# A change to a kernel

A Trainium2 kernel in Tile for eight cores. Each change is traced through the code before it is run; then its result is given, and at the end why.

## The inputs

From the reference program:

~~~python
D_MODEL = 1024
BATCH = 1
SEQ = 1024
DEPTH = 1
MIX_WIDTH = D_MODEL
RET_HEADS = 4
RET_DK = MIX_WIDTH // (2 * RET_HEADS)
RET_DV = MIX_WIDTH // (2 * RET_HEADS)
RET_WIDTH = RET_HEADS * RET_DV
RET_CHUNK = 128
DIFF_HEADS = 4
DIFF_DQK = MIX_WIDTH // (4 * DIFF_HEADS)
DIFF_DV = 2 * DIFF_DQK
DIFF_WIDTH = DIFF_HEADS * DIFF_DV
Q_BLOCK = 128
IN_SPLITS = [RET_HEADS * RET_DK, RET_HEADS * RET_DK, RET_WIDTH, RET_WIDTH,
             DIFF_HEADS * 2 * DIFF_DQK, DIFF_HEADS * 2 * DIFF_DQK, DIFF_WIDTH]
IN_COLS = sum(IN_SPLITS)
IN_OFFSETS = [int(o) for o in np.cumsum(IN_SPLITS)[:-1]]
PEER_HEADS = 8
PEER_TOPK = 16
N_KEYS = 128
N_EXPERTS = N_KEYS * N_KEYS
PEER_DQ = 256
PEER_TOKEN_BLOCK = 128
RMS_EPS = 1e-6
NEG_INF = -1e30
kernel_name = "hybrid_retnet_diffattn_peer"
_drawn_inputs = setup_float32
def setup_float32(seed: int = 0) -> dict:
    key = jax.random.key(0)
    ks = jax.random.split(key, 13)
    f = jnp.float32
    x = jax.random.normal(ks[0], (BATCH, SEQ, D_MODEL), f)
    norm_mix_g = 1.0 + 0.02 * jax.random.normal(ks[1], (DEPTH, D_MODEL), f)
    w_in = jax.random.normal(ks[2], (DEPTH, D_MODEL, IN_COLS), f) * D_MODEL ** -0.5
    diff_lambda = 0.1 * jax.random.normal(ks[3], (DEPTH, 4, DIFF_DQK), f)
    diff_subln_g = 1.0 + 0.02 * jax.random.normal(ks[4], (DEPTH, DIFF_DV), f)
    w_out = jax.random.normal(ks[5], (DEPTH, MIX_WIDTH, D_MODEL), f) * MIX_WIDTH ** -0.5
    norm_ffn_g = 1.0 + 0.02 * jax.random.normal(ks[6], (DEPTH, D_MODEL), f)
    peer_wq = jax.random.normal(ks[7], (DEPTH, D_MODEL, PEER_HEADS * PEER_DQ), f) * D_MODEL ** -0.5
    peer_subkeys = jax.random.normal(ks[8], (DEPTH, PEER_HEADS, 2, N_KEYS, PEER_DQ // 2), f) * (PEER_DQ // 2) ** -0.5
    peer_u = jax.random.normal(ks[9], (DEPTH, N_EXPERTS, D_MODEL), f) * D_MODEL ** -0.5
    peer_v = jax.random.normal(ks[10], (DEPTH, N_EXPERTS, D_MODEL), f) * PEER_TOPK ** -0.5
    final_norm_g = 1.0 + 0.02 * jax.random.normal(ks[11], (D_MODEL,), f)
    return {"x": x, "norm_mix_g": norm_mix_g, "w_in": w_in, "diff_lambda": diff_lambda,
            "diff_subln_g": diff_subln_g, "w_out": w_out, "norm_ffn_g": norm_ffn_g,
            "peer_wq": peer_wq, "peer_subkeys": peer_subkeys, "peer_u": peer_u,
            "peer_v": peer_v, "final_norm_g": final_norm_g}
def setup_float32(seed=0):
    import zlib
    import numpy as np
    out = dict(_drawn_inputs(seed))
    spreads = {}
    factors = {'diff_lambda': 7.069, 'diff_subln_g': 4.006, 'norm_ffn_g': 9.808, 'final_norm_g': 8.041}
    for name, (base, spread) in spreads.items():
        noise = np.random.default_rng([zlib.crc32(name.encode()), seed]).standard_normal(out[name].shape)
        drawn = base * np.exp(spread * noise) if base else spread * noise
        out[name] = __import__('jax').numpy.asarray(drawn.astype(out[name].dtype))
    for name, factor in factors.items():
        out[name] = (out[name] * factor).astype(out[name].dtype)
    return out
def setup_inputs():
    return {k: jnp.asarray(v).astype(jnp.bfloat16) for k, v in setup_float32(0).items()}
~~~

## The kernel

This version passes the check below. Parts that the changes do not touch are left out, as marked.

~~~python
from contextlib import ExitStack
import numpy as np
import ml_dtypes
import concourse.bass as bass
import concourse.tile as tile
from concourse import mybir
from concourse.replica_groups import get_hbm_peer
F32 = mybir.dt.float32
F16 = mybir.dt.float16
BF = mybir.dt.bfloat16
U16 = mybir.dt.uint16
OP = mybir.AluOpType
AF = mybir.ActivationFunctionType
AX = mybir.AxisListType
# ... lines 15 to 21 left out
def _tables():
    r = np.arange(128)
    m = np.arange(128)
    dmask = np.zeros((8, 128, 2, 4, 128), np.float64)
# ... lines 26 to 28 left out
    for c in range(8):
# ... lines 30 to 34 left out
        for u in range(2):
            for d in range(4):
                dist = 256 * d + qoff[None, :] - koff[u][:, None]
                dmask[c, :, u, 3 - d, :] = np.where(dist >= 0, np.exp(lg * np.maximum(dist, 0)), 0.0) * 128.0 ** -0.5
            causal[c, :, u, :] = np.where(qoff[:, None] >= koff[u][None, :], 0.0, -1e30)
            causT[c, :, u, :] = causal[c, :, u, :].T
# ... lines 41 to 45 left out
    return dict(
        dmask=dmask.astype(np.float16),
# ... lines 48 to 53 left out
        ones=np.ones((128, 128), np.float16),
        idf=np.eye(128).astype(np.float16),
        idb=np.eye(128).astype(ml_dtypes.bfloat16),
# ... lines 57 to 59 left out
def kernel(tc, ins, outs):
    nc = tc.nc
    tab = {k: nc.inline_tensor(np.ascontiguousarray(v), name="tab_" + k) for k, v in _tables().items()}
    x, w_in, w_out, wq = ins["x"], ins["w_in"], ins["w_out"], ins["peer_wq"]
    out = outs[0]
    ET = mybir.EngineType
    spid = nc.sync.snap(nc.sync.partition_id())
    spar = nc.sync.snap(spid % 2)
    shead = nc.sync.snap(spid // 2)
    V, S, G, T = nc.vector, nc.scalar, nc.gpsimd, nc.tensor
    K = 1024
# ... lines 71 to 75 left out
    with ExitStack() as es:
        cst = es.enter_context(tc.sbuf_pool(name="cst", bufs=1))
        big = es.enter_context(tc.sbuf_pool(name="big", bufs=1))
        sm = es.enter_context(tc.sbuf_pool(name="sm", bufs=3))
        ph = ExitStack()
        pools = [ph.enter_context(tc.psum_pool(name="psA1", bufs=3)), ph.enter_context(tc.psum_pool(name="psB1", bufs=2))]
        def bt(shape, dt, off, name):
            return big.tile(shape, dt, offset=int(off), name=name)
        def pa(shape, dt, name):
            return pools[0].tile(shape, dt, name=name, tag="a")
        def pb(shape, dt, name):
            return pools[1].tile(shape, dt, name=name, tag="b")
        idf = cst.tile([128, 128], F16, name="idf")
        idb = cst.tile([128, 128], BF, name="idb")
        gmix = cst.tile([128, 8], BF, name="gmix")
        gffn = cst.tile([128, 8], BF, name="gffn")
        xt = [bt([128, 2, 1024], BF, (96 + 4 * q) * K, f"x{q}") for q in range(2)]
        xv = x[0].rearrange("(i e two r) d -> e two r i d", e=2, two=2, r=64)
        def load_x(hf):
            for e in range(2):
                nc.sync.dma_start(
                    out=xt[hf][64 * e:64 * e + 64, :, :],
                    in_=xv[e, bass.ds(spar, 1), :, 2 * hf:2 * hf + 2, :].rearrange("o r i d -> (o r) i d"))
        win = {s: bt([128, 8, 128], BF, (112 + 2 * z) * K, f"win{s}") for z, s in enumerate((1, 5, 0, 4))}
        wvg = bt([128, 8, 3, 128], BF, 120 * K, "wvg")
        wv = w_in[0].rearrange("(k p) (s h c) -> s p k h c", p=128, s=7, h=4)
        wdst = {s: win[s][:] for s in (1, 5, 0, 4)}
        for z, s in enumerate((2, 6, 3)):
# ... lines 104 to 121 stand in the diff
        qB = bt([128, 512], F16, 134 * K, "qB")
        for t in kA + [qA]:
            G.memset(t[64:128, :], 0.0)
        for t in kB + [qB]:
            G.memset(t[0:64, :], 0.0)
        G.memset(qA[64:65, :], 1.0)
        G.memset(qB[0:1, :], 1.0)
        for u in range(2):
            G.memset(kA[u][96:97, :], 1.0)
            G.memset(kB[u][32:33, :], 1.0)
        negh = cst.tile([128, 16], F32, name="negh")
        G.memset(negh[:], -0.5)
        vv = [bt([128, 4, 2, 130], F16, 138 * K + 2304 * u, f"vv{u}") for u in range(2)]
        G.memset(vv[0][:, :, :, 128:130], 1.0)
        nmw = [[bt([128, 128], F16, 183 * K + 1024 + 256 * (4 * z + i), f"nmw{z}{i}") for i in range(4)] for z in range(2)]
        for z in range(2):
            for i in range(4):
                G.memset(nmw[z][i][:], 0.0)
        for u in range(2):
            kpsrc = tab["kpos"][bass.ds(spid, 1), u, :, :].rearrange("o p j -> (o p) j")
            nc.sync.dma_start(out=kA[u][64:65, :], in_=kpsrc)
# ... lines 143 to 155 stand in the diff
            G.tensor_tensor(out=dst, in0=dst, in1=negh[0:n, 0:dst.shape[1]], op=OP.pow)
        ss4 = cst.tile([128, 4], F32, name="ss4")
        rs4 = cst.tile([128, 4], F32, name="rs4")
        rs4h = cst.tile([128, 4], F32, name="rs4h")
        xT = bt([128, 8, 512], F16, 145 * K, "xT")
        rB = bt([128, 512], F32, 165 * K, "rB")
        wz = bt([128, 512], BF, 155 * K, "wz")
        V.memset(wz[:], 0.0)
        def warm(n):
            ps = pa([128, 512], F32, "warm")
            for _ in range(n):
                T.matmul(ps[:], wz[:, 0:128], wz[:], start=True, stop=True)
        def xpose(hf):
            for z in range(2):
                ps = (pb if hf == 0 else pa)([128, 4, 2, 128], BF, f"pt{hf}{z}")
                for k in range(4):
                    for j in range(2):
# ... lines 173 to 180 stand in the diff
        def norm_sq(js):
# ... lines 182 to 188 stand in the diff
        def norms():
            V.tensor_scalar(out=rs4[:], in0=ss4[:], scalar1=1.0 / 1024, scalar2=1e-6, op0=OP.mult, op1=OP.add)
# ... lines 191 to 218 stand in the diff
        def proj_vg(b):
            ps = pb([128, 384], F32, "pp")
            for kt in range(8):
                T.matmul(ps[:], xT[:, kt, b * 128:(b + 1) * 128], wvg[:, kt, :, :].rearrange("p s c -> p (s c)"), start=kt == 0, stop=kt == 7)
            vlast = S.activation(out=vv[0][:, b, :, 0:128], in_=ps[:, 0:256].rearrange("p (s c) -> p s c", s=2), func=AF.Copy, scale=rs4[:, b:b + 1])
            th = sm.tile([128, 128], F32, name="th", bufs=2)
            rg = sm.tile([128, 128], F32, name="rg", bufs=2)
            S.activation(out=th[:], in_=ps[:, 256:384], func=AF.Tanh, scale=rs4h[:, b:b + 1])
            V.tensor_scalar(out=rg[:], in0=ps[:, 256:384], scalar1=rs4[:, b:b + 1], scalar2=None, op0=OP.mult)
            V.scalar_tensor_tensor(out=sil[:, b, :], in0=th[:], scalar=1.0, in1=rg[:], op0=OP.add, op1=OP.mult)
            return vlast
        ysend = bt([128, 8, 2, 64], F16, 161 * K, "ysend")
        yrecv = bt([128, 2, 8, 64], F16, 163 * K, "yrecv")
        nlam = cst.tile([128, 1], F32, name="nlam")
        gsf = cst.tile([128, 128], F32, name="gsf")
        PT, smk = {}, {}
        halves = ((qA, kA, 96), (qB, kB, 32))
        def blk(i):
            return slice(i * 128, (i + 1) * 128)
        psS = {}
        def att_s(i, z):
            n = i + 1
            q_, k_, row = halves[z]
            ps = psS[i, z] = pa([128, 2, 512], F32, "psS")
            for u in range(2):
                if i:
                    T.matmul(ps[:, u, 0:i * 128], q_[:, blk(i)], k_[u][:, 0:i * 128], start=True, stop=True)
                T.matmul(ps[:, u, blk(i)], q_[:, blk(i)], k_[u][:, blk(i)], start=True, stop=False)
                T.matmul(ps[:, u, blk(i)], idb[:], causal[:, 0, u, :], start=False, stop=True)
            with nc.allow_low_precision("row max rounded to fp16"):
                V.tensor_reduce(out=nmw[z][i][:, row:row + 1], in_=ps[:, :, 0:n * 128], axis=AX.XY, op=OP.max, negate=True)
        def att_p(i, z):
            q_, k_, row = halves[z]
            pn = psS[i, z][:, 0, 0:128]
            T.matmul(pn, nmw[z][i][:], idf[:], start=True, stop=True)
            S.activation(out=q_[row:row + 1, blk(i)], in_=psS[i, z][row:row + 1, 0, 0:128], func=AF.Copy)
        def att_t(i, z):
            n = i + 1
            q_, k_, row = halves[z]
            ps = pa([128, 2, 4, 128], F32, "psT")
            for u in range(2):
                for kb in range(n):
                    T.matmul(ps[:, u, kb, :], k_[u][:, blk(kb)], q_[:, blk(i)], start=True, stop=kb != i)
                    if kb == i:
                        T.matmul(ps[:, u, kb, :], idb[:], causal[:, 1, u, :], start=False, stop=True)
            PT[i, z] = bt([128, 2, 4, 128], F16, (96 + 4 * i + 2 * z) * K, f"PT{i}{z}")
            S.activation(out=PT[i, z][:, :, 0:n, :], in_=ps[:, :, 0:n, :], func=AF.Exp)
# ... lines 266 to 327 stand in the diff
            for kt in range(8):
                T.transpose(pt[:, kt, :], un[e1][:, kt * 128:(kt + 1) * 128], idb[:])
            eng = eng or ("a" if e1 % 2 else "v")
            if eng == "a":
                S.activation(out=uT[e1][:], in_=pt[:], func=AF.Copy)
            else:
                V.tensor_copy(out=uT[e1][:], in_=pt[:])
        with tc.manual_schedule(engines={ET.PE}):
            warm(9)
            norm_sq((0, 1))
            xpose(0)
            xpose(1)
# ... lines 340 to 354 stand in the diff
        blk8 = cst.tile([128, 128], F32, name="blk8")
        blk4 = cst.tile([64, 64], F32, name="blk4")
        rep4 = cst.tile([4, 64], BF, name="rep4")
# ... lines 358 to 371 stand in the diff
            skn = bt([128, 16, 128], BF, 88 * K, "skn")
# ... lines 373 to 388 stand in the diff
                    peer = get_hbm_peer(arm.pa)
                    for (d, s_), sem in zip(remote[:3], cc.sems):
# ... lines 391 to 412 stand in the diff
            nc.sync.dma_start(out=blk8[:], in_=tab["blk8"][:, :])
            nc.sync.dma_start(out=blk4[:], in_=tab["blk4"][:, :])
# ... lines 415 to 482 stand in the diff
        for e1 in range(4):
            load_v(e1)
        def skpose():
            for q in range(2):
                pt = pb([128, 8, 128], BF, "pu")
                for kt in range(8):
# ... lines 489 to 522 stand in the diff
            Sc = bt([128, 16, 128], F32, 152 * K, "Sc")
            def q_mm(g):
                ps = pb([128, 4, 128], F32, "pq")
                for j in range(4):
                    hs = g * 4 + j
                    for kt in range(8):
                        T.matmul(ps[:, j, :], wqs[:, kt, hs * 128:(hs + 1) * 128], xnT[:, kt, :], start=kt == 0, stop=kt == 7)
                V.tensor_copy(out=qT[:, g * 4:g * 4 + 4, :], in_=ps[:])
            def s_mm(g):
                ps2 = pb([128, 4, 128], F32, "pq")
                for j in range(4):
                    hs = g * 4 + j
                    T.matmul(ps2[:, j, :], qT[:, hs, :], skT[:, hs, :], start=True, stop=True)
                S.activation(out=Sc[:, g * 4:g * 4 + 4, :], in_=ps2[:], func=AF.Copy)
            q_mm(0)
            x2T = bt([128, 8, 128], F16, 176 * K, "x2T")
            pgf = pb([128, 128], F32, "pgf")
            T.matmul(pgf[:], rep8[:], g8[:], start=True, stop=True)
            V.tensor_copy(out=gfp[:], in_=pgf[:])
            pgf4 = pb([64, 256], F32, "pgf4")
            T.matmul(pgf4[:], rep4[:], g4[:], start=True, stop=True)
            V.tensor_copy(out=gfp4[:], in_=pgf4[:])
            pxt = pb([128, 8, 128], F16, "pxt")
            for kt in range(8):
                T.transpose(pxt[:, kt, :], x2h[:, kt * 128:(kt + 1) * 128], idf[:])
            S.activation(out=x2T[:], in_=pxt[:], func=AF.Copy)
# ... lines 549 to 554 stand in the diff
            nc.sync.dma_start(out=iotax[:], in_=tab["iotax"][:, :, :])
            vals = bt([128, 16, 16], F32, 180 * K, "vals")
            idxs = cst.tile([128, 16, 16], U16, name="idxs")
            cand = bt([128, 8, NCAND], F32, 181 * K, "cand")
            ctop = cst.tile([128, 8, 16], F32, name="ctop")
            cpos = cst.tile([128, 8, 16], U16, name="cpos")
            W3 = cst.tile([128, 3, 8, 16], F16, name="W3")
            WT = cst.tile([128, 3, 128], F16, name="WT")
            def topk():
                for hs in range(16):
                    S2 = sm.tile([128, 128], F32, name="S2", bufs=2)
                    V.max(out=vals[:, hs, 0:8], in_=Sc[:, hs, :])
                    V.match_replace(out=S2[:], in_to_replace=vals[:, hs, 0:8], in_values=Sc[:, hs, :], imm_value=BIGNEG)
# ... lines 568 to 570 left out
                idf16 = sm.tile([128, 16, 16], F16, name="idf16", bufs=1)
# ... lines 572 to 574 left out
                for (a0, a1) in ((0, 1), (1, 2), (2, 3), (3, 4), (4, 5), (5, 8), (8, 16)):
                    n, na = SEG[a0], a1 - a0
                    o = int(START[a0])
                    V.tensor_tensor(
                        out=cand[:, :, o:o + n * na].rearrange("p h (a n) -> p h a n", a=na),
                        in0=vh[:, :, 0, a0:a1].unsqueeze(3).to_broadcast([128, 8, na, n]),
                        in1=vh[:, :, 1, 0:n].unsqueeze(2).to_broadcast([128, 8, na, n]),
                        op=OP.add)
                for h in range(8):
                    c2 = sm.tile([128, NCAND], F32, name="c2", bufs=2)
# ... lines 585 to 589 left out
                ce = sm.tile([128, 8, 16], F32, name="ce", bufs=1)
                V.tensor_tensor(out=ce[:], in0=ctop[:], in1=ctop[:, :, 0:1].to_broadcast([128, 8, 16]), op=OP.subtract)
                S.activation(out=ce[:], in_=ce[:], func=AF.Exp)
                csum = sm.tile([128, 8], F32, name="csum", bufs=1)
                V.tensor_reduce(out=csum[:], in_=ce[:], axis=AX.X, op=OP.add)
                crec = sm.tile([128, 8], F32, name="crec", bufs=1)
                V.reciprocal(out=crec[:], in_=csum[:])
                V.tensor_tensor(out=W3[:, 0, :, :], in0=ce[:], in1=crec[:].unsqueeze(2).to_broadcast([128, 8, 16]), op=OP.mult)
                pf = sm.tile([128, 8, 16], F16, name="pf", bufs=1)
                V.tensor_copy(out=pf[:], in_=cpos[:])
                d1 = sm.tile([128, 8, 15], F16, name="d1", bufs=1)
                V.tensor_tensor(out=d1[:], in0=ih[:, :, 0, 1:16], in1=ih[:, :, 0, 0:15], op=OP.subtract)
# ... lines 602 to 606 left out
                bsum = sm.tile([128, 8, 16], F16, name="bsum", bufs=1)
                isum = sm.tile([128, 8, 16], F16, name="isum", bufs=1)
                def b4(ap, n):
                    return ap.unsqueeze(1).to_broadcast([128, 8, n, 16])
                with nc.allow_low_precision("small exact integers"):
                    V.tensor_tensor(out=ge[:, :, 0:15, :], in0=pf[:].unsqueeze(2).to_broadcast([128, 8, 15, 16]), in1=b4(startx, 15), op=OP.is_ge)
                    V.tensor_tensor(out=tmp[:, :, 0:15, :], in0=ge[:, :, 0:15, :], in1=b4(dstartx, 15), op=OP.mult)
                    V.tensor_reduce(out=bsum[:], in_=tmp[:, :, 0:15, :].rearrange("p h a k -> p h k a"), axis=AX.X, op=OP.add)
                    V.tensor_tensor(out=bsum[:], in0=pf[:], in1=bsum[:], op=OP.subtract)
                    V.tensor_tensor(out=tmp[:, :, 0:15, :], in0=ge[:, :, 0:15, :], in1=d1[:].unsqueeze(3).to_broadcast([128, 8, 15, 16]), op=OP.mult)
                    V.tensor_reduce(out=isum[:], in_=tmp[:, :, 0:15, :].rearrange("p h a k -> p h k a"), axis=AX.X, op=OP.add)
                    V.tensor_tensor(out=W3[:, 1, :, :], in0=isum[:], in1=ih[:, :, 0, 0:1].to_broadcast([128, 8, 16]), op=OP.add)
                    V.tensor_tensor(out=ge[:], in0=bsum[:].unsqueeze(2).to_broadcast([128, 8, 16, 16]), in1=b4(iota16, 16), op=OP.is_equal)
                    V.tensor_tensor(out=tmp[:], in0=ge[:], in1=ih[:, :, 1, :].unsqueeze(3).to_broadcast([128, 8, 16, 16]), op=OP.mult)
                    V.tensor_reduce(out=W3[:, 2, :, :], in_=tmp[:].rearrange("p h a k -> p h k a"), axis=AX.X, op=OP.add)
            def wpose():
                ptw = pb([128, 3, 128], F16, "ptw")
                for q in range(3):
                    T.transpose(ptw[:, q, :], W3[:, q, :, :].rearrange("p h k -> p (h k)"), idf[:])
                V.tensor_copy(out=WT[:], in_=ptw[:])
            act = bt([128, 8, 16, 128], F16, 112 * K, "act")
            def u_mm(e1):
                for hf in range(2):
                    ps = pa([128, 512], F32, "pact")
                    for kt in range(8):
                        T.matmul(ps[:], uT[e1][:, kt, :], xall[:, :, kt, hf * 64:(hf + 1) * 64], start=kt == 0, stop=kt == 7)
# ... lines 633 to 661 left out
            def g_send(i):
                cc = cc_[0]
                inc = cc.remote_dma_broadcast_einops(gdst[i][:], gs[i][:], remote_sem=cc.sems[i], rearrange="R p S e t -> S p R e t")
# ... lines 665 to 669 left out
            def v_mm(i):
# ... lines 671 to 679 left out
                for db in range(8):
                    single = last and db >= 6
                    if db % 2 == 0 or single:
                        po = pa([128, 2, 128], F32, "pv")
# ... lines 684 to 706 left out
                inc = cc.remote_dma_broadcast_einops(orecv[i][:], os_[:], remote_sem=cc.sems[8 + i], rearrange="R p S t k -> S p R t k")
# ... lines 708 to 750 left out
            def r_send(i):
                fo = fin[i]
                cc = cc_[0]
                inc = cc.remote_dma_broadcast_einops(frecv[i][:], fo[:], remote_sem=cc.sems[16 + i], repeat="R p c -> S p R c")
# ... lines 755 to 782 left out
~~~

## The check

Each version is built for the chip and then run in the instruction-level simulator with its race detector on. The run must end, and the outputs must be finite and agree with the reference within bounds. A version can fail by a data race, a semaphore race, a deadlock, NaN or inf, wrong values, a read of memory that it has not written, or a refusal by the build. The simulator fills memory that was never written with NaN and refuses most reads of bytes that still belong to an earlier tile. Tile gives a tile its slot at its first write; tiles of one tag take their slots in the order in which the code first writes them, while other ready work may be reordered; a deadlock over slots is found when the kernel is built. The race detector takes semaphore waits and drains, with what follows from them, as order. Queue order serves between TensorE's matmuls and transposes, except in the row-tile case below; on another engine it does not order a compute instruction's write after an earlier compute instruction's read, whatever the distance. It also counts as data races, when nothing orders them, two engines on one PSUM bank and 32-partition quadrant, reads included; two matmuls from different row tiles of one tiling mode into one bank and quadrant; and two Pool instructions in which different Q7 cores both read or both write the same 16 partitions, the cores being counted from each operand's start partition. A wait on an engine's compute instruction covers its earlier compute instructions. Most reads of SBUF or PSUM bytes last written under another tensor's name are refused, padding included.

## Change 1, to the kernel above

~~~diff
--- before.py
+++ after.py
@@ -104,18 +104,20 @@
             wdst[s] = wvg[:, :, z, :]
         def load_w(s):
             nc.sync.dma_start(out=wdst[s], in_=wv[s, :, :, bass.ds(shead, 1), :].rearrange("p k o c -> p k (o c)"))
+        nc.scalar.dma_start(out=idb[:], in_=tab["idb"][:, :])
+        nc.scalar.dma_start(out=gmix[:], in_=ins["norm_mix_g"][0].rearrange("(k p) -> p k", p=128), allow_slow_non_contiguous=True)
         wrm = cst.tile([128, 1], F32, name="wrm")
         G.memset(wrm[:], 0.0)
         S.activation(out=wrm[:], in_=wrm[:], func=AF.Exp)
-        nc.scalar.dma_start(out=idb[:], in_=tab["idb"][:, :])
-        nc.scalar.dma_start(out=gmix[:], in_=ins["norm_mix_g"][0].rearrange("(k p) -> p k", p=128), allow_slow_non_contiguous=True)
+        ones = cst.tile([128, 128], F16, name="ones")
         load_x(0)
         load_x(1)
-        for s in (1, 5, 4, 0, 2, 6, 3):
-            load_w(s)
-        nc.scalar.dma_start(out=idf[:], in_=tab["idf"][:, :])
-        ones = cst.tile([128, 128], F16, name="ones")
-        nc.scalar.dma_start(out=ones[:], in_=tab["ones"][:, :])
+        load_w(5)
+        nc.sync.dma_start(out=idf[:], in_=tab["idf"][:, :])
+        load_w(1)
+        nc.sync.dma_start(out=ones[:], in_=tab["ones"][:, :])
+        load_w(4)
+        load_w(0)
         kA = [bt([128, 512], F16, (129 + 2 * u) * K, f"kA{u}") for u in range(2)]
         kB = [bt([128, 512], F16, (130 + 2 * u) * K, f"kB{u}") for u in range(2)]
         qA = bt([128, 512], F16, 133 * K, "qA")
@@ -143,13 +145,17 @@
             nc.sync.dma_start(out=kB[u][0:1, :], in_=kpsrc)
         causal = bt([128, 2, 2, 128], BF, 128 * K, "causal")
         nc.sync.dma_start(out=causal[:], in_=tab["causal"][bass.ds(spid, 1), :, :, :, :].rearrange("o p z u j -> (o p) z u j"))
+        for z in (2, 6, 3):
+            load_w(z)
         dmask = bt([128, 2, 4, 128], F16, 126 * K, "dmask")
-        nc.sync.dma_start(out=dmask[:], in_=tab["dmask"][bass.ds(spid, 1), :, :, :, :].rearrange("o p u d m -> (o p) u d m"))
         dl = cst.tile([128, 4, 64], BF, name="dl")
-        nc.sync.dma_start(out=dl[:], in_=ins["diff_lambda"][0:1, :, :].to_broadcast([128, 4, 64]))
         gsub = cst.tile([128, 128], BF, name="gsub")
-        nc.sync.dma_start(out=gsub[:], in_=ins["diff_subln_g"][0:1, :].to_broadcast([128, 128]))
-        nc.sync.dma_start(out=gffn[:], in_=ins["norm_ffn_g"][0].rearrange("(k p) -> p k", p=128), allow_slow_non_contiguous=True)
+        def load_misc():
+            first = nc.sync.dma_start(out=dl[:], in_=ins["diff_lambda"][0:1, :, :].to_broadcast([128, 4, 64]))
+            nc.sync.dma_start(out=gsub[:], in_=ins["diff_subln_g"][0:1, :].to_broadcast([128, 128]))
+            nc.sync.dma_start(out=gffn[:], in_=ins["norm_ffn_g"][0].rearrange("(k p) -> p k", p=128), allow_slow_non_contiguous=True)
+            nc.sync.dma_start(out=dmask[:], in_=tab["dmask"][bass.ds(spid, 1), :, :, :, :].rearrange("o p u d m -> (o p) u d m"))
+            return first
         gmf = cst.tile([128, 8], F32, name="gmf")
         V.tensor_copy(out=gmf[:], in_=gmix[:])
         def pow_rstd(dst, n):
@@ -173,8 +179,8 @@
                         kt = 4 * z + k
                         T.transpose(ps[:, k, j, :], xt[hf][:, j, kt * 128:(kt + 1) * 128], idb[:])
                 cols = slice(hf * 256, (hf + 1) * 256)
-                if z == 0:
-                    V.tensor_tensor(out=xT[:, 0:4, cols], in0=ps[:].rearrange("p k j m -> p k (j m)"), in1=gmf[:, 0:4].unsqueeze(2).to_broadcast([128, 4, 256]), op=OP.mult)
+                if z == 0 or hf == 0:
+                    V.tensor_tensor(out=xT[:, 4 * z:4 * z + 4, cols], in0=ps[:].rearrange("p k j m -> p k (j m)"), in1=gmf[:, 4 * z:4 * z + 4].unsqueeze(2).to_broadcast([128, 4, 256]), op=OP.mult)
                 else:
                     for k in range(4):
                         S.activation(out=xT[:, 4 + k, cols], in_=ps[:, k, :, :].rearrange("p j m -> p (j m)"), func=AF.Copy, scale=gmf[:, 4 + k:5 + k])
@@ -182,7 +188,7 @@
             for j in js:
                 src = xt[j // 2][:, j % 2, :]
                 junk = bt([128, 1024], BF, (167 + 2 * (j % 2)) * K, f"junk{j}")
-                if j % 2:
+                if j != 2:
                     S.activation(out=junk[:], in_=src, func=AF.Square, accum_out=ss4[:, j:j + 1])
                 else:
                     V.scalar_tensor_tensor(out=junk[:], in0=src, scalar=1.0, in1=src, op0=OP.mult, op1=OP.mult, accum_out=ss4[:, j:j + 1])
@@ -191,28 +197,29 @@
             pow_rstd(rs4[:], 128)
             V.tensor_scalar(out=rs4h[:], in0=rs4[:], scalar1=0.5, scalar2=None, op0=OP.mult)
         def norm_rows():
-            pr = pb([128, 4, 128], F32, "prB")
+            pr = pa([128, 4, 128], F32, "prB")
             for j in range(4):
-                dg = sm.tile([128, 128], F16, name="dg", bufs=2)
+                dg = sm.tile([128, 128], F16, name="dg", bufs=4)
                 V.tensor_scalar(out=dg[:], in0=idf[:], scalar1=rs4[:, j:j + 1], scalar2=None, op0=OP.mult)
                 T.matmul(pr[:, j, :], ones[:], dg[:], start=True, stop=True)
             S.activation(out=rB[:], in_=pr[:].rearrange("p j m -> p (j m)"), func=AF.Copy)
         kr = [bt([128, 512], F16, (135 + u) * K, f"kr{u}") for u in range(2)]
         qr = bt([128, 512], F16, 137 * K, "qr")
         sil = bt([128, 4, 128], F32, 143 * K, "sil")
-        def proj(s):
-            ps = pb([128, 512], F32, "pp")
-            for kt in range(8):
+        def proj_mm(s, kts, ps=None):
+            if ps is None:
+                ps = pa([128, 512], F32, "pp")
+            for kt in kts:
                 T.matmul(ps[:], win[s][:, kt, :], xT[:, kt, :], start=kt == 0, stop=kt == 7)
+            return ps
+        def proj_ev(s, ps):
             if s == 1:
-                norm_rows()
-            if s == 1:
-                V.tensor_tensor(out=kr[0][:], in0=ps[:], in1=rB[:], op=OP.mult)
+                return V.tensor_tensor(out=kr[0][:], in0=ps[:], in1=rB[:], op=OP.mult)
             elif s == 0:
                 V.tensor_tensor(out=qr[:], in0=ps[:], in1=rB[:], op=OP.mult)
             elif s == 5:
                 V.tensor_tensor(out=kA[0][0:64, :], in0=ps[0:64, :], in1=rB[0:64, :], op=OP.mult)
-                return V.tensor_tensor(out=kB[0][64:128, :], in0=ps[64:128, :], in1=rB[64:128, :], op=OP.mult)
+                V.tensor_tensor(out=kB[0][64:128, :], in0=ps[64:128, :], in1=rB[64:128, :], op=OP.mult)
             else:
                 V.scalar_tensor_tensor(out=qA[0:64, :], in0=ps[0:64, :], scalar=0.125, in1=rB[0:64, :], op0=OP.mult, op1=OP.mult)
                 V.scalar_tensor_tensor(out=qB[64:128, :], in0=ps[64:128, :], scalar=0.125, in1=rB[64:128, :], op0=OP.mult, op1=OP.mult)
@@ -266,62 +273,69 @@
         def att_r(i):
             n = i + 1
             smk[i] = bt([128, 2, 4, 128], F16, (145, 147, 167, 169)[i] * K, f"smk{i}")
-            ps = pa([128, 2, 4, 128], F32, "pr")
             for u in range(2):
+                ps = pb([128, 4, 128], F32, "pr")
                 for kb in range(n):
-                    T.matmul(ps[:, u, kb, :], kr[u][:, blk(kb)], qr[:, blk(i)], start=True, stop=True)
-            V.tensor_tensor(out=smk[i][:, :, 0:n, :], in0=ps[:, :, 0:n, :], in1=dmask[:, :, 3 - i:4, :], op=OP.mult)
+                    T.matmul(ps[:, kb, :], kr[u][:, blk(kb)], qr[:, blk(i)], start=True, stop=True)
+                V.tensor_tensor(out=smk[i][:, u, 0:n, :], in0=ps[:, 0:n, :], in1=dmask[:, u, 3 - i:4, :], op=OP.mult)
         po = {}
         pos = {}
         def att_av(i):
-            po = pa([128, 3, 130], F32, "po")
+            late = i < 2
+            po = (pa if late else pb)([128, 3, 130], F32, "po")
             kbs = [(u, kb) for u in range(2) for kb in range(i + 1)]
             for z in range(3):
                 w = 129
                 for t, (u, kb) in enumerate(kbs):
                     lhs = smk[i] if z == 0 else PT[i, z - 1]
                     T.matmul(po[:, z, 0:w], lhs[:, u, kb, :], vv[u][:, kb, min(z, 1), 0:w], start=t == 0, stop=t == len(kbs) - 1)
+            if late:
+                pos[i] = po
+                return
             pos[i] = bt([128, 3, 130], F32, (112 + 2 * i) * K, f"pos{i}")
             if i % 2:
                 S.activation(out=pos[i][:, :, 0:129], in_=po[:, :, 0:129], func=AF.Copy)
             else:
                 V.tensor_copy(out=pos[i][:, :, 0:129], in_=po[:, :, 0:129])
         def att_norm(g):
-            ss = sm.tile([128, 2, 2], F32, name="ssy", bufs=2)
-            rs = sm.tile([128, 4], F32, name="rsy", bufs=2)
-            rs3 = rs[:].rearrange("p (z j) -> p z j", z=2)
+            ssr = sm.tile([128, 2], F32, name="ssr", bufs=2)
+            ssd = sm.tile([128, 2], F32, name="ssd", bufs=2)
             for j in (1, 0):
-                i = 2 * g + j
                 jk = sm.tile([128, 128], F16, name="jk", bufs=2)
-                S.activation(out=jk[:], in_=pos[i][:, 0, 0:128], func=AF.Square, accum_out=ss[:, 0, j:j + 1])
+                S.activation(out=jk[:], in_=pos[2 * g + j][:, 0, 0:128], func=AF.Square, accum_out=ssr[:, j:j + 1])
+            V.tensor_scalar(out=ssr[:], in0=ssr[:], scalar1=4.0 / 128, scalar2=4e-6, op0=OP.mult, op1=OP.add)
+            pow_rstd(ssr[:], 128)
+            dyl = {}
+            for j in (1, 0):
+                p_ = pos[2 * g + j]
                 rz = sm.tile([128, 2], F32, name="rz", bufs=4)
-                V.reciprocal(out=rz[:].unsqueeze(2), in_=pos[i][:, 1:3, 128:129])
+                V.reciprocal(out=rz[:].unsqueeze(2), in_=p_[:, 1:3, 128:129])
                 V.tensor_tensor(out=rz[:, 1:2], in0=rz[:, 1:2], in1=nlam[:], op=OP.mult)
-                dy = pos[i][:, 1, 0:128]
-                V.tensor_scalar(out=dy, in0=dy, scalar1=rz[:, 0:1], scalar2=None, op0=OP.mult)
-                V.scalar_tensor_tensor(out=dy, in0=pos[i][:, 2, 0:128], scalar=rz[:, 1:2], in1=dy, op0=OP.mult, op1=OP.add)
+                dy = dyl[j] = bt([128, 128], F32, (112 + 2 * j) * K, f"dy{j}")[:] if g == 0 else p_[:, 1, 0:128]
+                V.tensor_scalar(out=dy, in0=p_[:, 1, 0:128], scalar1=rz[:, 0:1], scalar2=None, op0=OP.mult)
+                V.scalar_tensor_tensor(out=dy, in0=p_[:, 2, 0:128], scalar=rz[:, 1:2], in1=dy, op0=OP.mult, op1=OP.add)
                 jk2 = sm.tile([128, 128], F16, name="jk", bufs=2)
-                S.activation(out=jk2[:], in_=dy, func=AF.Square, accum_out=ss[:, 1, j:j + 1])
-            V.tensor_scalar(out=rs3[:, 0, :], in0=ss[:, 0, :], scalar1=4.0 / 128, scalar2=4e-6, op0=OP.mult, op1=OP.add)
-            V.tensor_scalar(out=rs3[:, 1, :], in0=ss[:, 1, :], scalar1=1.0 / 128, scalar2=1e-6, op0=OP.mult, op1=OP.add)
-            pow_rstd(rs[:], 128)
+                V.scalar_tensor_tensor(out=jk2[:], in0=dy, scalar=1.0, in1=dy, op0=OP.mult, op1=OP.mult, accum_out=ssd[:, j:j + 1])
+            V.tensor_scalar(out=ssd[:], in0=ssd[:], scalar1=1.0 / 128, scalar2=1e-6, op0=OP.mult, op1=OP.add)
+            pow_rstd(ssd[:], 128)
             yy = sm.tile([128, 2, 2, 128], F16, name="yy", bufs=2)
             for j in range(2):
                 i = 2 * g + j
-                V.scalar_tensor_tensor(out=yy[:, 0, j, :], in0=pos[i][:, 0, 0:128], scalar=rs3[:, 0, j:j + 1], in1=sil[:, i, :], op0=OP.mult, op1=OP.mult)
-                V.scalar_tensor_tensor(out=yy[:, 1, j, :], in0=pos[i][:, 1, 0:128], scalar=rs3[:, 1, j:j + 1], in1=gsf[:], op0=OP.mult, op1=OP.mult)
+                V.scalar_tensor_tensor(out=yy[:, 0, j, :], in0=pos[i][:, 0, 0:128], scalar=ssr[:, j:j + 1], in1=sil[:, i, :], op0=OP.mult, op1=OP.mult)
+            for j in range(2):
+                V.scalar_tensor_tensor(out=yy[:, 1, j, :], in0=dyl[j], scalar=ssd[:, j:j + 1], in1=gsf[:], op0=OP.mult, op1=OP.mult)
             return yy
         def att_yT(g, yy):
             pty = pb([128, 2, 2, 128], F16, "pty")
             for k in range(2):
                 for j in range(2):
                     T.transpose(pty[:, k, j, :], yy[:, k, j, :], idf[:])
-            V.tensor_copy(out=ysend[:, 4 * g:4 * g + 4, :, :].rearrange("p (j s) k m -> p k j s m", j=2), in_=pty[:].rearrange("p k j (s m) -> p k j s m", s=2))
+            return V.tensor_copy(out=ysend[:, 4 * g:4 * g + 4, :, :].rearrange("p (j s) k m -> p k j s m", j=2), in_=pty[:].rearrange("p k j (s m) -> p k j s m", s=2))
         uT = [bt([128, 8, 128], BF, 2 * K * (e + 4), f"uT{e}") for e in range(16)]
         uview = ins["peer_u"][0]
         un = {}
         def load_u(e1):
-            un[e1] = bt([128, 1024], BF, ((155, 157, 159, 171, 173, 175, 177, 179, 181)[e1 % 9]) * K, f"un{e1}")
+            un[e1] = bt([128, 1024], BF, (155, 157, 159, 171, 173, 175, 177, 179, 181, 155, 157, 165, 167, 169, 171, 173)[e1] * K, f"un{e1}")
             return nc.sync.dma_start(out=un[e1][:], in_=uview[bass.ds(spid * 2048 + e1 * 128, 128), :])
         def upose(e1, eng=None):
             pt = pb([128, 8, 128], BF, "pu")
@@ -340,15 +354,6 @@
             norm_sq((2, 3))
             norms()
             warm(12)
-        lp = bt([128, 2, 64], F32, 183 * K, "lp")
-        lsum = sm.tile([128, 2], F32, name="lsum")
-        lex = sm.tile([128, 2], F32, name="lex")
-        dl4 = dl[:].rearrange("p (a b) d -> p a b d", b=2)
-        V.tensor_tensor(out=lp[:], in0=dl4[:, :, 0, :], in1=dl4[:, :, 1, :], op=OP.mult)
-        V.tensor_reduce(out=lsum[:], in_=lp[:], axis=AX.X, op=OP.add)
-        S.activation(out=lex[:], in_=lsum[:], func=AF.Exp)
-        V.scalar_tensor_tensor(out=nlam[:], in0=lex[:, 1:2], scalar=-0.2, in1=lex[:, 0:1], op0=OP.add, op1=OP.subtract)
-        V.tensor_scalar(out=gsf[:], in0=gsub[:], scalar1=0.8, scalar2=None, op0=OP.mult)
         gfp = cst.tile([128, 128], BF, name="gfp")
         g8 = cst.tile([8, 128], BF, name="g8")
         rep8 = cst.tile([8, 128], BF, name="rep8")
@@ -358,14 +363,13 @@
         g4 = cst.tile([4, 256], BF, name="g4")
         gfp4 = cst.tile([64, 256], BF, name="gfp4")
         gff = cst.tile([128, 8], F32, name="gff")
-        V.tensor_copy(out=gff[:], in_=gffn[:])
         ups = iter(range(16))
         def up(k=1, eng=None):
             for _ in range(k):
                 upose(next(ups), eng)
         def after(inst, dep):
             tc.add_manual_dep(inst.ins, dep.ins.name, mybir.DependencyInfo(mybir.DependencyClass.Sync, mybir.DependencyReason.DATA), reason="bulk loads follow the key/value exchange")
-        remote = [(kr[1][:], kr[0][:]), (kA[1][0:64, :], kA[0][0:64, :]), (kB[1][64:128, :], kB[0][64:128, :]), (vv[1][:], vv[0][:])]
+        remote = [(kA[1][0:64, :], kA[0][0:64, :]), (kB[1][64:128, :], kB[0][64:128, :]), (kr[1][:], kr[0][:]), (vv[1][:], vv[0][:])]
         with tc.manual_schedule(engines={ET.PE, ET.SP}):
             wo = bt([128, 8, 1024], BF, 72 * K, "wo")
             wov = w_out[0].rearrange("(k p) d -> p k d", p=128)
@@ -373,16 +377,16 @@
             skT = bt([128, 16, 128], BF, 92 * K, "skT")
             wqs = bt([128, 8, 2048], BF, 40 * K, "wqs")
             def load_q(kt):
-                nc.sync.dma_start(out=wqs[:, kt, :], in_=wq[0, kt * 128:(kt + 1) * 128, :])
+                return nc.sync.dma_start(out=wqs[:, kt, :], in_=wq[0, kt * 128:(kt + 1) * 128, :])
             def load_wo(q):
                 return nc.sync.dma_start(out=wo[:, 2 * q:2 * q + 2, :], in_=wov[:, 2 * q:2 * q + 2, :])
-            proj(1)
-            kdone = proj(5)
-            after(load_u(0), kdone)
-            for e1 in range(1, 9):
-                load_u(e1)
-            load_wo(0)
-            load_wo(1)
+            xown = bt([128, 1024], BF, 153 * K, "xown")
+            p5 = proj_mm(5, range(8))
+            p1 = proj_mm(1, range(4))
+            norm_rows()
+            proj_mm(1, range(4, 8), p1)
+            proj_ev(5, p5)
+            kdone = proj_ev(1, p1)
             U = [(3, 0), (3, 1), (2, 0), (2, 1), (1, 0), (1, 1), (0, 0), (0, 1)]
             with tc.collective(replica_groups=GROUPS, shared_outs=[d for d, _ in remote], sems=4, stream="kv") as cc:
                 for arm in tc.SwitchCoreId([ET.Pool], n=128):
@@ -391,22 +395,43 @@
                         cc.remote_dma(d, s_, remote_sem=sem, pid=peer.peer_pid, routing_id=peer.peer_routing_id, dma_engine_mask=peer.peer_dma_mask)
                 for (d, s_), sem in zip(remote[:3], cc.sems):
                     cc.wait_inc(sem, 16, acquire=[d])
-                proj_vg(0)
-                proj_vg(1)
-                proj(4)
+                proj_ev(4, proj_mm(4, range(8)))
+                proj_ev(0, proj_mm(0, range(8)))
+                after(load_misc(), kdone)
+                for e1 in range(9):
+                    load_u(e1)
+                load_wo(0)
+                lp = bt([128, 2, 64], F32, 183 * K, "lp")
+                lsum = sm.tile([128, 2], F32, name="lsum")
+                lex = sm.tile([128, 2], F32, name="lex")
+                dl4 = dl[:].rearrange("p (a b) d -> p a b d", b=2)
+                V.tensor_tensor(out=lp[:], in0=dl4[:, :, 0, :], in1=dl4[:, :, 1, :], op=OP.mult)
+                V.tensor_reduce(out=lsum[:], in_=lp[:], axis=AX.X, op=OP.add)
+                S.activation(out=lex[:], in_=lsum[:], func=AF.Exp)
+                V.scalar_tensor_tensor(out=nlam[:], in0=lex[:, 1:2], scalar=-0.2, in1=lex[:, 0:1], op0=OP.add, op1=OP.subtract)
+                V.tensor_scalar(out=gsf[:], in0=gsub[:], scalar1=0.8, scalar2=None, op0=OP.mult)
+                V.tensor_copy(out=gff[:], in_=gffn[:])
                 att_s(*U[0])
                 att_s(*U[1])
+                proj_vg(0)
+                att_p(*U[0])
+                att_t(*U[0])
+                att_s(*U[2])
+                proj_vg(1)
+                att_p(*U[1])
+                att_t(*U[1])
+                att_s(*U[3])
                 proj_vg(2)
-                att_s(*U[2])
-                att_p(*U[0])
-                att_p(*U[1])
-                att_t(*U[0])
+                att_p(*U[2])
+                att_t(*U[2])
+                att_s(*U[4])
                 vdone = proj_vg(3)
                 for arm in tc.SwitchCoreId([ET.Pool], n=128):
                     peer = get_hbm_peer(arm.pa)
                     cc.remote_dma(vv[1][:], vv[0][:], remote_sem=cc.sems[3], pid=peer.peer_pid, routing_id=peer.peer_routing_id, dma_engine_mask=peer.peer_dma_mask)
                 cc.wait_inc(cc.sems[3], 16, acquire=[vv[1][:]])
-            after(load_wo(2), vdone)
+            after(load_wo(1), vdone)
+            load_wo(2)
             load_wo(3)
             nc.sync.dma_start(out=g8[:], in_=ins["final_norm_g"][:].rearrange("(k c) -> k c", k=8))
             nc.sync.dma_start(out=rep8[:], in_=tab["rep8"][:, :])
@@ -415,68 +440,45 @@
             nc.sync.dma_start(out=rep4[:], in_=tab["rep4"][:, :])
             nc.sync.dma_start(out=g4[:], in_=ins["final_norm_g"][:].rearrange("(k c) -> k c", k=4))
             nc.sync.dma_start(out=skn[:], in_=ins["peer_subkeys"][0].rearrange("h s k d -> k (h s) d"))
-            load_q(0)
-            load_q(1)
-            proj(0)
-            att_s(*U[3])
-            att_p(*U[2])
-            att_t(*U[1])
-            up()
-            att_s(*U[4])
+            nc.sync.dma_start(out=xown[:], in_=x[0, bass.ds(spid * 128, 128), :])
+            for kt in range(5):
+                load_q(kt)
             att_p(*U[3])
-            att_t(*U[2])
+            att_t(*U[3])
+            att_s(*U[5])
             att_r(3)
-            up()
-            load_u(9)
-            load_u(10)
-            load_q(2)
-            att_s(*U[5])
             att_p(*U[4])
-            att_t(*U[3])
-            up()
+            att_t(*U[4])
             att_s(*U[6])
+            att_r(2)
             att_p(*U[5])
-            att_t(*U[4])
-            att_r(2)
-            up()
-            load_u(11)
-            load_u(12)
-            load_q(3)
+            att_t(*U[5])
             att_s(*U[7])
+            att_av(3)
             att_p(*U[6])
-            att_t(*U[5])
-            up()
-            att_p(*U[7])
             att_t(*U[6])
             att_r(1)
-            up()
-            load_u(13)
-            load_u(14)
-            load_q(4)
+            att_p(*U[7])
             att_t(*U[7])
-            att_r(0)
-            up()
-            load_u(15)
-            load_q(5)
-            load_q(6)
-            load_q(7)
-            att_av(3)
             att_av(2)
             yy1 = att_norm(1)
+            att_r(0)
             att_av(1)
             att_av(0)
             yy0 = att_norm(0)
             up(2)
             att_yT(1, yy1)
-            up(1)
-            att_yT(0, yy0)
             up(2)
+            ydone = att_yT(0, yy0)
             ph.close()
             pools[0] = es.enter_context(tc.psum_pool(name="psA", bufs=4))
             pools[1] = es.enter_context(tc.psum_pool(name="psB", bufs=4))
+            after(load_q(5), ydone)
+            load_q(6)
+            load_q(7)
+            for e1 in range(9, 16):
+                load_u(e1)
         xchg(yrecv[:], ysend[:], "y", rearrange="R p S k m -> S p k R m")
-        xown = bt([128, 1024], BF, 153 * K, "xown")
-        nc.sync.dma_start(out=xown[:], in_=x[0, bass.ds(spid * 128, 128), :])
         vt = [bt([128, 1024], BF, 2 * K * e, f"v{e}") for e in range(16)]
         def load_v(e1):
             nc.sync.dma_start(out=vt[e1][:], in_=ins["peer_v"][0][bass.ds(spid * 2048 + e1 * 128, 128), :])
@@ -489,34 +491,40 @@
                     T.transpose(pt[:, kt, :], skn[:, q * 8 + kt, :], idb[:])
                 V.tensor_copy(out=skT[:, q * 8:q * 8 + 8, :], in_=pt[:])
         with tc.manual_schedule(engines={ET.PE}):
-            up(2)
-            skpose()
+            up(5)
             x2h = bt([128, 1024], F16, 150 * K, "x2h")
-            sx = sm.tile([128, 2], F32, name="sx", bufs=1)
+            sx = sm.tile([128, 3], F32, name="sx", bufs=1)
+            n_sq = 0
             for hf in range(2):
-                c = slice(hf * 512, hf * 512 + 512)
                 px = pa([128, 512], F32, "px")
                 for kind in range(2):
                     for h in range(4):
                         kb = kind * 4 + h
-                        T.matmul(px[:], yrecv[:, kind, 2 * h:2 * h + 2, :].rearrange("p r m -> p (r m)"), wo[:, kb, c], start=kb == 0, stop=kb == 7)
-                V.tensor_tensor(out=x2h[:, c], in0=px[:], in1=xown[:, c], op=OP.add)
-                jx = bt([128, 512], F16, (144 + hf) * K, f"jx{hf}")
-                S.activation(out=jx[:], in_=x2h[:, c], func=AF.Square, accum_out=sx[:, hf:hf + 1])
+                        T.matmul(px[:], yrecv[:, kind, 2 * h:2 * h + 2, :].rearrange("p r m -> p (r m)"), wo[:, kb, hf * 512:hf * 512 + 512], start=kb == 0, stop=kb == 7)
+                for o_, w in (((0, 512),) if hf == 0 else ((0, 256), (256, 256))):
+                    c = slice(hf * 512 + o_, hf * 512 + o_ + w)
+                    V.tensor_tensor(out=x2h[:, c], in0=px[:, o_:o_ + w], in1=xown[:, c], op=OP.add)
+                    jx = bt([128, w], F16, (144 + hf) * K + o_ * 2, f"jx{hf}{o_}")
+                    S.activation(out=jx[:], in_=x2h[:, c], func=AF.Square, accum_out=sx[:, n_sq:n_sq + 1])
+                    n_sq += 1
+            skpose()
             up(2)
             rx = sm.tile([128, 1], F32, name="rx", bufs=1)
-            V.tensor_scalar(out=rx[:], in0=sx[:, 0:1], scalar1=sx[:, 1:2], scalar2=1.0 / 1024, op0=OP.add, op1=OP.mult)
-            V.tensor_scalar(out=rx[:], in0=rx[:], scalar1=1e-6, scalar2=None, op0=OP.add)
+            V.tensor_scalar(out=sx[:, 0:1], in0=sx[:, 0:1], scalar1=1024e-6, scalar2=None, op0=OP.add)
+            V.tensor_scalar(out=sx[:, 0:1], in0=sx[:, 0:1], scalar1=sx[:, 1:2], scalar2=None, op0=OP.add)
+            V.tensor_scalar(out=rx[:], in0=sx[:, 2:3], scalar1=sx[:, 0:1], scalar2=1.0 / 1024, op0=OP.add, op1=OP.mult)
             pow_rstd(rx[:], 128)
-            dgx = sm.tile([128, 128], F16, name="dg", bufs=2)
+            dgx = sm.tile([128, 128], F16, name="dg", bufs=4)
             V.tensor_scalar(out=dgx[:], in0=idf[:], scalar1=rx[:], scalar2=None, op0=OP.mult)
             xnT = cst.tile([128, 8, 128], F16, name="xnT")
-            pxn = [pb([128, 4, 128], F32, "pxn") for _ in range(2)]
-            for kt in range(8):
-                T.matmul(pxn[kt // 4][:, kt % 4, :], x2h[:, kt * 128:(kt + 1) * 128], dgx[:], start=True, stop=True)
-            V.tensor_tensor(out=xnT[:, 0:4, :], in0=pxn[0][:], in1=gff[:, 0:4].unsqueeze(2).to_broadcast([128, 4, 128]), op=OP.mult)
-            for kt in range(4, 8):
-                S.activation(out=xnT[:, kt, :], in_=pxn[1][:, kt - 4, :], func=AF.Copy, scale=gff[:, kt:kt + 1])
+            pxn = [pb([128, 4, 128], F32, "pxn") for _ in range(3)]
+            slot = {4: (0, 0), 5: (0, 1), 6: (0, 2), 0: (1, 0), 1: (1, 1), 2: (1, 2), 3: (1, 3), 7: (2, 0)}
+            for kt, (b, j) in slot.items():
+                T.matmul(pxn[b][:, j, :], x2h[:, kt * 128:(kt + 1) * 128], dgx[:], start=True, stop=True)
+            V.tensor_tensor(out=xnT[:, 0:4, :], in0=pxn[1][:], in1=gff[:, 0:4].unsqueeze(2).to_broadcast([128, 4, 128]), op=OP.mult)
+            for kt in (4, 5, 6):
+                S.activation(out=xnT[:, kt, :], in_=pxn[0][:, kt - 4, :], func=AF.Copy, scale=gff[:, kt:kt + 1])
+            V.tensor_scalar(out=xnT[:, 7, :], in0=pxn[2][:, 0, :], scalar1=gff[:, 7:8], scalar2=None, op0=OP.mult)
             xall = bt([128, 8, 8, 128], F16, 96 * K, "xall")
             xchg(xall[:], xnT[:], "x", repeat="R p k t -> S p R k t")
             qT = bt([128, 16, 128], F16, 160 * K, "qT")
@@ -549,6 +557,7 @@
             for g in range(1, 4):
                 q_mm(g)
                 s_mm(g - 1)
+                up(2 if g < 3 else 1)
             dec = bt([128, 736], F16, 183 * K - 384, "dec")
             nc.sync.dma_start(out=dec[:], in_=tab["dec"][:, :])
             iotax = bt([128, 128, 16], F16, 183 * K + 1536 - 384, "iotax")
~~~

### Trace

1. The hunks in order.
   - idb/gmix loads move earlier on ACT; idf/ones loads move to SP; weight loads are reordered.
   - dmask, dl, gsub and gffn loads go into `load_misc`.
   - xpose(0) is evacuated on V for both z; norm_sq uses V only for j == 2.
   - norm_rows moves to tag a with dg bufs=4; proj is split into `proj_mm`/`proj_ev`.
   - att_r takes one tag-b bank per u; att_av(0) and att_av(1) stay in PSUM; att_norm uses ssr/ssd and dy tiles.
   - un offsets for e1 9 to 15 change; the lambda block moves.
   - `remote` is reordered, and the PE/SP schedule is rewritten.
   - xown loads early; x2h is split, with sx of three columns; pxn becomes three tiles; `up` calls are redistributed.

2. Early loads. Does any reader come before its writer? `gmf` copies gmix after its DMA. norm_rows reads idf and ones, both loaded before the manual block. `load_w` covers 5, 1, 4, 0, then 2, 6, 3: all seven. `V.tensor_copy(out=gff[:], in_=gffn[:])`, `lp` and `gsf` stand after `after(load_misc(), kdone)`; dmask is first read in att_r(3), later still. Each tile has its writer first in program order.

3. xpose and norm_sq. For hf=0, z=1, V writes `xT[:, 4:8, 0:256]` with `gmf[:, 4:8]`: [128,4,256] on both sides, one PSUM input. junk0/junk2 share 167K and junk1/junk3 share 169K, in code order. All four ss4 columns are still written.

4. PSUM tag a at the projections: three slots of two banks. p5, p1 and pr are live together, three in all. Can pr be starved? The earlier warm and pt tiles are released by PE and by V/S copies that need nothing later. p1 runs kt 0 to 3, then pr's matmuls hit another slot's bank, then kt 4 to 7 with start false. Since the Trainium skill's PSUM page confines first_mm clearing to the bank written, p1's partial sum survives. The slot for proj 4 comes from pr after rB. No PE instruction ahead depends on a later one.

5. `proj_ev`. s=5 writes kA[0][0:64] and kB[0][64:128]; s=1 returns its instruction, so kdone is not None; s=4 and s=0 follow. proj_mm(1) finishes kt=7 with stop before proj_ev(1).

6. Remote order. `remote[:3]` is now kA, kB, kr, with sems 0 to 2 for both send and wait; vv uses `cc.sems[3]` in both places. All three sources are written by proj_ev(5) and proj_ev(1) first. att_s reads kA[1] and kB[1] after the waits. The handshake and waits are the same calls, and the destination partitions 0:64 and 64:128 stay disjoint from the kpos and ones rows.

7. Tag a through attention. psS is released after att_p's S copy, psT after Exp.
   - First trip: s0, s1, then att_p(U0), t0 in the third slot, att_s(U2) taking s0's slot: s1, t0, s2.
   - Middle: att_p(U4), att_t(U4), att_s(U6) with s5 live: t4 and s6 take t3's and s4's freed slots.
   - Last: att_p(U7), att_t(U7), then po for i=1 and i=0. These hold two slots until att_norm(0), whose inputs PE has already produced.
   
   Every release hangs on earlier PE work.

8. Tag b, two slots of one bank: vg, pr, po (1560 bytes), pu and pty are all at most 2 KiB. att_r(3) takes two tiles, each freed by V's multiply. `dmask[:, u, 3 - i:4, :]` gives i+1 blocks, equal to n.

9. att_norm(0) reads PSUM. Do S's Square and V's reciprocal meet in one bank? Both touch pos[1], and the chip has no arbitration for such reads. Both accesses go through one Tile tile, where same-bank pairs of two engines are serialised by dependencies. `V.scalar_tensor_tensor(out=dy, in0=p_[:, 2, 0:128], ..., in1=dy)` has one PSUM input, dy being SBUF; the sil product likewise. Thus the skill's one-PSUM-input rule holds. Column 129 is never read. For g=1, dy stays a slice of the SBUF pos tile. ssr and ssd columns are both filled before the pow. jk rotates two slots whose contents nobody reads.

10. dy1 at 114K and dy0 at 112K lie over win5 and win1, read only by finished projections; pos[2] and pos[3] at 116K and 118K lie over win0 and win4. smk0 and smk1 at 145K and 147K lie over xT, whose last reader proj_vg(3) comes before att_r(1).

11. un offsets. un0 to un8 occupy 155–161K and 171–183K; ysend starts at 161K and lp at 183K. un9 and un10 reuse un0 and un1, un11 covers rB, un12 and un13 cover smk2 and smk3, un14 and un15 reuse un3 and un4. Does SP deadlock? Before load_u(9), PE has uposes 0 to 3. load_u(15) waits for upose(4), the first of `up(5)`, whose data un4 was loaded earlier. PE does not need un15 until the last `up(1)`. No cycle.

12. `up` totals: 2+2+5+2+2+2+1 = 16, matching `iter(range(16))`. Sc (152–160K) covers xown, un9, un10 and part of un2; uposes 9 and 10 come in the `up(2)` before s_mm(0). x2T (176–178K) covers un5 and un6, uposed in `up(5)`. vals and cand lie over un7 and un8, also uposed there.

13. xown at 153–155K: xT ends at 145+8 = 153K, wz starts at 155K, so no live tile is under it. V reads it at px, after its DMA in program order.

14. x2h: chunks 0:512, 512:768, 768:1024 fill sx 0, 1, 2. jx tiles sit at 144K (1 KiB), 145K and 145K+512 (512 bytes each). rx = (sx2 + sx0 + 1024e-6 + sx1)/1024 = mean + 1e-6, as before.

15. pxn: slot order writes tile 0 (kt 4, 5, 6), tile 1 (kt 0 to 3), tile 2 (kt 7), so first writes follow tag order. The evacuations match: S reads `kt - 4` = 0 to 2 in tile 0, V reads tile 1 and `pxn[2][:, 0, :]`. All eight kt are covered; three of four slots are used.

16. The manual deps: load_q and load_wo return their DMA; ydone and vdone are instructions on V and S. load_q(5) waits for ydone, which needs only loads already queued. `sm` grows by about 512 bytes for dg; the total cannot be formed with lines left out, and the growth is small.

17. Weighing: no step ended in a fault. The riskiest new access is att_norm(0) reading po in PSUM from S and V together; it is closed by tile dependencies on one bank and by dy being placed in SBUF. Next is load_u(15) waiting on a later upose, closed by PE needing nothing from SP's later queue before that upose. The forecast is a pass, with residual risk in left-out space totals.

Verdict before the run: it passes the check (chance of passing: 82 in 100).

### Result

The version passed the check.

## Why change 1 passed

A near version deadlocked:

~~~text
concourse.bass_interp.DeadlockException: Deadlock detected!
Tile v4_1414 (needed by I-1854, InstDMACopy from kernel.py::484) is waiting for a slot of tag 'offset=8192 bytes=2048 bufs=1 align_bytes=32' of pool 'big' (bufs=1); all of that tag's slots are held by uT0_206.
Tile qT_1581 (needed by I-1616, InstTensorCopy from kernel.py::538) is waiting for a slot of tag 'offset=163840 bytes=4096 bufs=1 align_bytes=32' of pool 'big' (bufs=1); live tiles on the bytes of that tag's free slots: un11_1394.
[cut]
~~~

From that version to this one:

~~~diff
--- before.py
+++ after.py
@@ -336,5 +336,5 @@
         un = {}
         def load_u(e1):
-            un[e1] = bt([128, 1024], BF, ((155, 157, 159, 171, 173, 175, 177, 179, 181)[e1 % 9]) * K, f"un{e1}")
+            un[e1] = bt([128, 1024], BF, (155, 157, 159, 171, 173, 175, 177, 179, 181, 155, 157, 165, 167, 169, 171, 173)[e1] * K, f"un{e1}")
             return nc.sync.dma_start(out=un[e1][:], in_=uview[bass.ds(spid * 2048 + e1 * 128, 128), :])
         def upose(e1, eng=None):
@@ -558,5 +558,5 @@
                 q_mm(g)
                 s_mm(g - 1)
-                up(2 if g == 1 else 1)
+                up(2 if g < 3 else 1)
             dec = bt([128, 736], F16, 183 * K - 384, "dec")
             nc.sync.dma_start(out=dec[:], in_=tab["dec"][:, :])
~~~

The easiest place to break was a late expert row tile lying over a buffer needed before that tile is transposed. `qT` starts at 160K and takes 4 KiB. Its first write is the V copy in `q_mm(0)`. Eleven uposes, `un0` to `un10`, stand before `q_mm(0)` on PE; upose(11) follows `s_mm(0)`, whose matmuls read `qT`.

In the near version `[e1 % 9]` put `un11` at 159K to 161K, over the first KiB of `qT`. The copy waited for `un11`, its release waited for upose(11), and that stood behind `s_mm(0)` in PE's manual order. The message names this pair: `qT_1581` with `un11_1394` live on its bytes. The other line, `v4` waiting for `uT0`, is likely a consequence, since u_mm comes later.

The new table puts `un11` to `un15` at 165K to 175K. That clears `qT` (160K to 164K), `Sc` (152K to 160K) and `x2T` (176K to 178K). The old offsets of `un14` and `un15`, 175K and 177K, also lay over `x2T`; the printed message does not show that wait. The other line that differs is no part of the printed cycle: upose(11) follows `s_mm(0)` in both versions. With it the near version's printed `up` calls come to 2+2+5+2+2+1+1 = 15, so un15 was not transposed there; the new line brings them to 16.

The rule, from message and code: a tile cannot take bytes of a live tile, so that tile's last reader must not depend on the new tile. The near build gave no program for a chip.

The trace in hindsight. The forecast was right. Steps 11 and 12 carried it: step 11 placed `un11` over `rB`, `un14` and `un15` over `un3` and `un4`, and found upose(4) early enough; step 12 matched `Sc`, `x2T`, `vals` and `cand` with uposes already done. One detail of step 1 is false: it says that the un offsets change for e1 9 to 15, but `[e1 % 9]` already gave un9 and un10 155K and 157K, so only un11 to un15 move. Step 11 places them rightly, and the forecast does not turn on it.

The gap is `qT`: step 12 never set its 160K to 164K against `un2`, `ysend`, `yrecv` or `un11`, and step 17 ranked other accesses as riskiest. The pass settles the doubt over `load_u(15)` and the space totals that step 16 left open over unprinted lines. The PSUM reads in att_norm(0) also passed, in the simulator only.

To carry over. When prefetch tiles get fixed offsets and a manual engine order consumes them late, check every tile on those bytes: the last reader of the old tile must come before any instruction on that engine that needs the new one.
